# Shared-expert residual in the routing phase: the ALPHA scaling and column reorder of x1 move to the Scalar engine, the PSUM add stays on the Vector engine

A Trainium2 kernel in raw Bass, reviewed for correctness before it was run.

## The reference

~~~python
import math
import jax, jax.numpy as jnp
from jax import lax
import numpy as np
D_MODEL = 1024
BATCH = 1
SEQ = 1024
DEPTH = 1
SSM_GROUP = 16
SSM_GROUPS = 32
SSM_WIDTH = SSM_GROUP * SSM_GROUPS
SSM_STATE = 64
HEAD_DIM = 64
HEADS_PER_GROUP = 8
ATTN_PATTERNS = ((128, 1), (512, 4), (2048, 16))
N_ATTN_GROUPS = 3
ATTN_WIDTH = HEADS_PER_GROUP * HEAD_DIM
QKV_WIDTH = N_ATTN_GROUPS * ATTN_WIDTH
QBLK = 128
IN_WIDTH = SSM_WIDTH + 3 * QKV_WIDTH + 2 * D_MODEL
SPLIT_POINTS = (SSM_WIDTH, SSM_WIDTH + QKV_WIDTH, SSM_WIDTH + 2 * QKV_WIDTH,
                SSM_WIDTH + 3 * QKV_WIDTH, SSM_WIDTH + 3 * QKV_WIDTH + D_MODEL)
N_EXPERTS = 64
TOP_K = 8
N_EXPERT_GROUPS = 8
TOPK_GROUPS = 4
EXPERT_HIDDEN = 256
SHARED_HIDDEN = 256
ROUTED_SCALE = 2.5
DISPATCH_BLK = 128
LN_EPS = 1e-5
DEEPNORM_ALPHA = (2 * DEPTH) ** 0.25
DEEPNORM_BETA = (8 * DEPTH) ** -0.25
kernel_name = "s5_dilated_attn_gated_moe_deepnorm"
def layer_norm(x, g, b):
    xf = x.astype(jnp.float32)
    mu = jnp.mean(xf, axis=-1, keepdims=True)
    var = jnp.mean(jnp.square(xf - mu), axis=-1, keepdims=True)
    y = (xf - mu) * lax.rsqrt(var + LN_EPS) * g.astype(jnp.float32) + b.astype(jnp.float32)
    return y.astype(x.dtype)
def swiglu(x, w_gate, w_up, w_down):
    return (jax.nn.silu(x @ w_gate) * (x @ w_up)) @ w_down
def s5_branch(u, lam_re, lam_im, log_dt, b_re, b_im, c_re, c_im, d_skip, w_glu):
    B, L, _ = u.shape
    f32 = jnp.float32
    lam = lax.complex(lam_re.astype(f32), lam_im.astype(f32))
    dt = jnp.exp(log_dt.astype(f32))[:, None]
    lam_bar = jnp.exp(lam * dt)
    b_bar = ((lam_bar - 1.0) / lam)[:, :, None] * lax.complex(b_re.astype(f32), b_im.astype(f32))
    c = lax.complex(c_re.astype(f32), c_im.astype(f32))
    ug = u.astype(f32).reshape(B, L, SSM_GROUPS, SSM_GROUP)
    bu = jnp.einsum('blgc,gpc->blgp', ug.astype(jnp.complex64), b_bar)
    a = jnp.broadcast_to(lam_bar, (1, L) + lam_bar.shape)
    def combine(e1, e2):
        a1, s1 = e1
        a2, s2 = e2
        return a1 * a2, a2 * s1 + s2
    _, states = lax.associative_scan(combine, (a, bu), axis=1)
    y = jnp.real(jnp.einsum('blgp,gcp->blgc', states, c)) + d_skip.astype(f32) * ug
    y = jax.nn.gelu(y.reshape(B, L, SSM_WIDTH))
    y = y * jax.nn.sigmoid(y @ w_glu.astype(f32))
    return y.astype(u.dtype)
def dilated_window_attention(q, k, v, window, dilation):
    B, L, H, Dh = q.shape
    steps = window // dilation
    n = L // dilation
    nb = -(-n // QBLK)
    pad = nb * QBLK - n
    def to_blocks(t):
        t = t.reshape(B, n, dilation, H, Dh).transpose(0, 2, 3, 1, 4)
        t = jnp.pad(t, ((0, 0), (0, 0), (0, 0), (0, pad), (0, 0)))
        return t.reshape(B, dilation, H, nb, QBLK, Dh)
    def with_prev(t):
        prev = jnp.pad(t, ((0, 0), (0, 0), (0, 0), (1, 0), (0, 0), (0, 0)))[:, :, :, :-1]
        return jnp.concatenate([prev, t], axis=4)
    qb = to_blocks(q)
    kc = with_prev(to_blocks(k))
    vc = with_prev(to_blocks(v))
    s = jnp.einsum('bdhnqc,bdhnkc->bdhnqk', qb, kc).astype(jnp.float32) * (HEAD_DIM ** -0.5)
    qi = jnp.arange(QBLK)[:, None]
    kj = jnp.arange(2 * QBLK)[None, :]
    dist = qi + QBLK - kj
    blk = jnp.arange(nb)[:, None, None]
    allowed = (dist >= 0) & (dist <= steps) & (blk * QBLK + kj - QBLK >= 0)
    s = jnp.where(allowed, s, -jnp.inf)
    m = jnp.max(s, axis=-1, keepdims=True)
    p = jnp.exp(s - m)
    denom = jnp.sum(p, axis=-1)
    o = jnp.einsum('bdhnqk,bdhnkc->bdhnqc', p, vc.astype(jnp.float32)) / denom[..., None]
    lse = m[..., 0] + jnp.log(denom)
    def from_blocks(t):
        t = t.reshape((B, dilation, H, nb * QBLK) + t.shape[5:])[:, :, :, :n]
        t = jnp.moveaxis(t, 3, 1)
        return t.reshape((B, L, H) + t.shape[4:])
    return from_blocks(o), from_blocks(lse)
def token_mixer(x, w_in, b_in, lam_re, lam_im, log_dt, b_re, b_im, c_re, c_im, d_skip,
                w_glu, w_br_ssm, w_br_attn, w_out):
    B, L, _ = x.shape
    proj = x @ w_in + b_in
    u, q, k, v, g_ssm, g_attn = jnp.split(proj, SPLIT_POINTS, axis=-1)
    y_ssm = s5_branch(u, lam_re, lam_im, log_dt, b_re, b_im, c_re, c_im, d_skip, w_glu) @ w_br_ssm
    q = q.reshape(B, L, N_ATTN_GROUPS, HEADS_PER_GROUP, HEAD_DIM)
    k = k.reshape(B, L, N_ATTN_GROUPS, HEADS_PER_GROUP, HEAD_DIM)
    v = v.reshape(B, L, N_ATTN_GROUPS, HEADS_PER_GROUP, HEAD_DIM)
    outs, lses = [], []
    for g, (window, dilation) in enumerate(ATTN_PATTERNS):
        o_g, lse_g = dilated_window_attention(q[:, :, g], k[:, :, g], v[:, :, g], window, dilation)
        outs.append(o_g)
        lses.append(lse_g)
    wts = jax.nn.softmax(jnp.stack(lses, axis=0), axis=0)
    y_attn = jnp.einsum('gblh,gblhc->blhc', wts, jnp.stack(outs, axis=0))
    y_attn = y_attn.reshape(B, L, ATTN_WIDTH).astype(x.dtype) @ w_br_attn
    merged = jax.nn.sigmoid(g_ssm) * y_ssm + jax.nn.sigmoid(g_attn) * y_attn
    return merged @ w_out
def moe_ffn(x, router_w, router_bias, w_gate, w_up, w_down, sh_gate, sh_up, sh_down):
    B, L, D = x.shape
    N = B * L
    x2 = x.reshape(N, D)
    scores = jax.nn.sigmoid((x2 @ router_w).astype(jnp.float32))
    sel = scores + router_bias.astype(jnp.float32)
    grp_score = lax.top_k(sel.reshape(N, N_EXPERT_GROUPS, N_EXPERTS // N_EXPERT_GROUPS), 2)[0].sum(-1)
    _, top_grp = lax.top_k(grp_score, TOPK_GROUPS)
    grp_mask = jax.nn.one_hot(top_grp, N_EXPERT_GROUPS).sum(axis=1) > 0
    expert_mask = jnp.repeat(grp_mask, N_EXPERTS // N_EXPERT_GROUPS, axis=1)
    _, idx = lax.top_k(jnp.where(expert_mask, sel, -jnp.inf), TOP_K)
    gates = jnp.take_along_axis(scores, idx, axis=1)
    gates = gates / jnp.sum(gates, axis=-1, keepdims=True) * ROUTED_SCALE
    nk = N * TOP_K
    flat_e = idx.reshape(nk)
    order = jnp.argsort(flat_e)
    sorted_e = flat_e[order]
    tok = (order // TOP_K).astype(jnp.int32)
    gate_sorted = gates.reshape(nk)[order]
    counts = jnp.bincount(flat_e, length=N_EXPERTS)
    start = jnp.cumsum(counts) - counts
    pad_counts = (counts + DISPATCH_BLK - 1) // DISPATCH_BLK * DISPATCH_BLK
    pad_end = jnp.cumsum(pad_counts)
    pad_start = pad_end - pad_counts
    dest = pad_start[sorted_e] + jnp.arange(nk, dtype=jnp.int32) - start[sorted_e]
    n_rows = nk + N_EXPERTS * DISPATCH_BLK
    n_blocks = n_rows // DISPATCH_BLK
    row_tok = jnp.zeros((n_rows,), jnp.int32).at[dest].set(tok)
    row_gate = jnp.zeros((n_rows,), jnp.float32).at[dest].set(gate_sorted)
    blk_e = jnp.minimum(jnp.searchsorted(pad_end, jnp.arange(n_blocks, dtype=jnp.int32) * DISPATCH_BLK,
                                         side='right'), N_EXPERTS - 1)
    def expert_block(acc, blk):
        e, rows, g = blk
        yb = swiglu(x2[rows], w_gate[e], w_up[e], w_down[e])
        return acc.at[rows].add(yb * g[:, None].astype(x2.dtype)), None
    routed, _ = lax.scan(expert_block, jnp.zeros_like(x2),
                         (blk_e, row_tok.reshape(n_blocks, DISPATCH_BLK),
                          row_gate.reshape(n_blocks, DISPATCH_BLK)))
    shared = swiglu(x2, sh_gate, sh_up, sh_down)
    return (routed + shared).reshape(B, L, D)
def setup_inputs(seed: int = 0) -> dict:
    key = jax.random.key(seed)
    ks = jax.random.split(key, 32)
    f32 = jnp.float32
    nrm = lambda k, shape, scale: jax.random.normal(k, shape, f32) * scale
    Dl = DEPTH
    lam_re = -0.5 + nrm(ks[3], (Dl, SSM_GROUPS, SSM_STATE), 0.01)
    lam_im = math.pi * jnp.arange(SSM_STATE, dtype=f32) + nrm(ks[4], (Dl, SSM_GROUPS, SSM_STATE), 0.01)
    log_dt = jax.random.uniform(ks[5], (Dl, SSM_GROUPS), f32, math.log(1e-3), math.log(1e-1))
    return {
        "x": nrm(ks[0], (BATCH, SEQ, D_MODEL), 1.0),
        "w_in": nrm(ks[1], (Dl, D_MODEL, IN_WIDTH), D_MODEL ** -0.5),
        "b_in": nrm(ks[2], (Dl, IN_WIDTH), 0.02),
        "ssm_lam_re": lam_re,
        "ssm_lam_im": lam_im,
        "ssm_log_dt": log_dt,
        "ssm_b_re": nrm(ks[6], (Dl, SSM_GROUPS, SSM_STATE, SSM_GROUP), (2 * SSM_GROUP) ** -0.5),
        "ssm_b_im": nrm(ks[7], (Dl, SSM_GROUPS, SSM_STATE, SSM_GROUP), (2 * SSM_GROUP) ** -0.5),
        "ssm_c_re": nrm(ks[8], (Dl, SSM_GROUPS, SSM_GROUP, SSM_STATE), (2 * SSM_STATE) ** -0.5),
        "ssm_c_im": nrm(ks[9], (Dl, SSM_GROUPS, SSM_GROUP, SSM_STATE), (2 * SSM_STATE) ** -0.5),
        "ssm_d": nrm(ks[10], (Dl, SSM_GROUPS, SSM_GROUP), 1.0),
        "w_glu": nrm(ks[11], (Dl, SSM_WIDTH, SSM_WIDTH), SSM_WIDTH ** -0.5),
        "w_br_ssm": nrm(ks[12], (Dl, SSM_WIDTH, D_MODEL), SSM_WIDTH ** -0.5 * DEEPNORM_BETA),
        "w_br_attn": nrm(ks[13], (Dl, ATTN_WIDTH, D_MODEL), ATTN_WIDTH ** -0.5 * DEEPNORM_BETA),
        "w_out": nrm(ks[14], (Dl, D_MODEL, D_MODEL), D_MODEL ** -0.5 * DEEPNORM_BETA),
        "ln1_g": 1.0 + nrm(ks[15], (Dl, D_MODEL), 0.02),
        "ln1_b": nrm(ks[16], (Dl, D_MODEL), 0.02),
        "router_w": nrm(ks[17], (Dl, D_MODEL, N_EXPERTS), D_MODEL ** -0.5),
        "router_bias": nrm(ks[18], (Dl, N_EXPERTS), 0.01),
        "exp_w_gate": nrm(ks[19], (Dl, N_EXPERTS, D_MODEL, EXPERT_HIDDEN), D_MODEL ** -0.5),
        "exp_w_up": nrm(ks[20], (Dl, N_EXPERTS, D_MODEL, EXPERT_HIDDEN), D_MODEL ** -0.5),
        "exp_w_down": nrm(ks[21], (Dl, N_EXPERTS, EXPERT_HIDDEN, D_MODEL), EXPERT_HIDDEN ** -0.5 * DEEPNORM_BETA),
        "sh_w_gate": nrm(ks[22], (Dl, D_MODEL, SHARED_HIDDEN), D_MODEL ** -0.5),
        "sh_w_up": nrm(ks[23], (Dl, D_MODEL, SHARED_HIDDEN), D_MODEL ** -0.5),
        "sh_w_down": nrm(ks[24], (Dl, SHARED_HIDDEN, D_MODEL), SHARED_HIDDEN ** -0.5 * DEEPNORM_BETA),
        "ln2_g": 1.0 + nrm(ks[25], (Dl, D_MODEL), 0.02),
        "ln2_b": nrm(ks[26], (Dl, D_MODEL), 0.02),
    }
def reference(x, w_in, b_in, ssm_lam_re, ssm_lam_im, ssm_log_dt, ssm_b_re, ssm_b_im, ssm_c_re, ssm_c_im,
              ssm_d, w_glu, w_br_ssm, w_br_attn, w_out, ln1_g, ln1_b, router_w, router_bias,
              exp_w_gate, exp_w_up, exp_w_down, sh_w_gate, sh_w_up, sh_w_down, ln2_g, ln2_b):
    for l in range(DEPTH):
        mix = token_mixer(x, w_in[l], b_in[l], ssm_lam_re[l], ssm_lam_im[l], ssm_log_dt[l],
                          ssm_b_re[l], ssm_b_im[l], ssm_c_re[l], ssm_c_im[l], ssm_d[l],
                          w_glu[l], w_br_ssm[l], w_br_attn[l], w_out[l])
        x = layer_norm(DEEPNORM_ALPHA * x + mix, ln1_g[l], ln1_b[l])
        ffn = moe_ffn(x, router_w[l], router_bias[l], exp_w_gate[l], exp_w_up[l], exp_w_down[l],
                      sh_w_gate[l], sh_w_up[l], sh_w_down[l])
        x = layer_norm(DEEPNORM_ALPHA * x + ffn, ln2_g[l], ln2_b[l])
    return x
_drawn_inputs = setup_inputs
def setup_inputs(seed=0):
    import zlib
    import numpy as np
    out = dict(_drawn_inputs(seed))
    spreads = {}
    factors = {'b_in': 3.845,
     'ssm_lam_re': 64.0,
     'ssm_lam_im': 25.8,
     'ssm_log_dt': 29.304,
     'ssm_b_re': 33.632,
     'ssm_b_im': 36.944,
     'ssm_c_re': 36.496,
     'ssm_c_im': 34.4,
     'ln2_g': 7.869,
     'ln2_b': 7.862}
    for name, (base, spread) in spreads.items():
        noise = np.random.default_rng([zlib.crc32(name.encode()), seed]).standard_normal(out[name].shape)
        drawn = base * np.exp(spread * noise) if base else spread * noise
        out[name] = __import__('jax').numpy.asarray(drawn.astype(out[name].dtype))
    for name, factor in factors.items():
        out[name] = (out[name] * factor).astype(out[name].dtype)
    return out
~~~

## The kernel before

This version passed the check below.

Parts that the change does not touch are left out, as marked.

~~~python
from contextlib import ExitStack
import numpy as np
import concourse.bass as bass
from concourse import mybir
F32 = mybir.dt.float32
F32R = mybir.dt.float32r
BF16 = mybir.dt.bfloat16
FP16 = mybir.dt.float16
I32 = mybir.dt.int32
ALU = mybir.AluOpType
ACT = mybir.ActivationFunctionType
AX = mybir.AxisListType
P = 128
D = 1024
L = 1024
KD = D // P
NT = L // P
SSM_W, SSM_C, SSM_G, SSM_N = 512, 16, 32, 64
PAIRS = SSM_G // 2
T = 8
NCH = L // T
KP0 = (T - 1) * SSM_C
NG, NH, DH = 3, 8, 64
HP = NH // 2
QKV = NG * NH * DH
IN_W = SSM_W + 3 * QKV + 2 * D
C_Q, C_K, C_V, C_GS, C_GA = SSM_W, SSM_W + QKV, SSM_W + 2 * QKV, SSM_W + 3 * QKV, SSM_W + 3 * QKV + D
NB_COL = IN_W // P
ROW = DH + 2
NE, EH = 64, 256
TOPK = 8
CAP = 160
REST = CAP - P
WIDTHS = (CAP, 152, 144, 136, P, 112, 96)
EMPTY = 2048.0
ITEMS = 192
NEG = -1.0e30
ROUND = 1.5 * 2.0 ** 23
ALPHA = 2.0 ** 0.25
LN_EPS = 1e-5
LO = 2.0 ** -3
# ... lines 42 to 65 left out
class Memory:
# ... lines 67 to 73 left out
    def sb(self, name, shape, dt=F32):
        return self.stack.enter_context(self.nc.sbuf_tensor(name, shape, dt))
    def ps(self, name, shape, dt=F32):
        return self.stack.enter_context(self.nc.psum_tensor(name, shape, dt))
    def sem(self, name):
        self.sems.append(self.nc.alloc_semaphore(name))
# ... lines 80 to 116 left out
SIN = [(-1.0) ** (6 - j) / float(np.prod(np.arange(1.0, 14 - 2 * j))) / 4.0 ** (6 - j) / 2.0 for j in range(7)]
COS = [(-1.0) ** (6 - j) / float(np.prod(np.arange(1.0, 13 - 2 * j))) / 4.0 ** (6 - j) * 2.0 for j in range(7)]
# ... lines 119 to 187 left out
class FirstWeights:
    RAW, WR, TURNS = 3, 2, NG * HP
# ... lines 190 to 212 left out
    def split_hi(self, act):
        act.wait_ge(self.ld_qk, 16)
        act.activation(self.q_hi, self.qk_raw, ACT.Copy, scale=-LO).then_inc(self.hi_made, 1)
    def split_lo(self, dve):
        dve.wait_ge(self.hi_made, 1)
        dve.scalar_tensor_tensor(out=self.q_lo, in0=self.qk_raw, scalar=-LO, in1=self.q_hi.bitcast(F32),
                                 op0=ALU.mult, op1=ALU.subtract).then_inc(self.lo_made, 1)
def mixer_input(nc, m, cst, io, xT_hi, xT_lo, keep, scr, first):
    with ExitStack() as stack:
        a = Memory(nc, stack)
        x_cols = keep["x_cols"]
        RAW, WR = 2, 2
# ... lines 225 to 261 left out
        ordered = m.sem("s5_ordered")
        staged, turned, copied_u, copied_w = m.sem("s5_staged"), m.sem("s5_turned"), m.sem("s5_ut"), m.sem("s5_wt")
        k_done, k_copied, v_done, v_copied = m.sem("s5_k"), m.sem("s5_kc"), m.sem("s5_v"), m.sem("s5_vc")
        stored, kd_ready = m.sem("mi_stored"), m.sem("kd_ready")
# ... lines 266 to 270 left out
        TURNS = SSM_G // 4
# ... lines 272 to 283 left out
        N_PAR, N_LAM = 5, 3
# ... lines 285 to 369 left out
        def opening_pool(pool):
# ... lines 371 to 381 left out
            for it in range(TURNS):
                if it == 0:
                    pool.wait_ge(u_evac, NT)
                elif it >= 2:
                    pool.wait_ge(turned, it - 1)
                pool.tensor_copy(u_stage[:, it % 2, :, :].rearrange("p g (s c) -> p g s c", s=T),
                                 u_tok[:, :, 64 * it:64 * it + 64].rearrange("p s (g c) -> p g s c", g=4)).then_inc(ordered, 1)
# ... lines 389 to 393 left out
        def opening_tensor(pe, fill):
# ... lines 395 to 419 left out
            def turn_stage(it):
# ... lines 421 to 426 left out
                for j in range(4):
                    ins = pe.transpose(ps_wt[it % 2][:, j // 2, j % 2, :], w_stage[:, it % 2, j // 2, j % 2, :], ident[:, :])
                ins.then_inc(turned, 1)
            turn_stage(0)
            for it in range(TURNS):
# ... lines 432 to 455 left out
        def opening_scalar(act):
# ... lines 457 to 462 left out
            def reversed_powers():
                act.wait_ge(pow_ready, 1)
                for n, name in enumerate(("re", "im")):
                    src = par["pow_" + name]
                    act.activation(par["rpow_" + name][:, :, :], src[:, :, T - 1::-1], ACT.Copy).then_inc(rpow_ready, 1)
                    for j in range(2):
                        sign = -1.0 if n and j else 1.0
                        act.activation(par["scan_fac"][:, n, PAIRS * j:PAIRS * j + PAIRS], src[:, :, T], ACT.Copy, scale=sign).then_inc(rpow_ready, 1)
            for k in range(KD):
                high(k)
# ... lines 473 to 487 left out
            def responses(it):
                act.wait_ge(turned, it + 1)
                act.activation(ut_of(it), ps_ut[it % 2], ACT.Copy).then_inc(copied_u, 1)
                if it:
# ... lines 492 to 499 left out
        def opening_vector(dve):
# ... lines 501 to 536 left out
            def stage(it):
                if it >= 2:
                    dve.wait_ge(turned, it - 1)
                J = (P, 2, T, SSM_C)
                for n, (w, part) in enumerate((("re", 0), ("im", 1), ("re", 1), ("im", 0))):
# ... lines 542 to 626 left out
def attention(nc, m, cst, io, xT_hi, xT_lo, keep, scr, first, late, merged, opening, out_first):
    with ExitStack() as stack:
        a = Memory(nc, stack)
        opening_sync, opening_tensor, opening_scalar, opening_vector, opening_pool = opening
        RAW, WR = 3, 2
        NBLK, NU, TURNS = 8, 16, NG * HP
        GU = NU * HP
# ... lines 634 to 670 left out
        HALVES = 2 * HP
        s5_op = first.v_raw[:, :, :].rearrange("p a b -> p (a b)").rearrange("p (j n) -> p j n", j=2)
        PAIR_AT = (7, 15, 19, 23, 27, 31, 33, 36, 38, 41, 44, 46, 49, 51, 53, 55)
        LATE = 16 * (HP - 1)
# ... lines 675 to 786 left out
        def act_split(act, n):
# ... lines 788 to 792 left out
            if h:
                act.wait_ge(proj_done, 4 * (h - 1) + 2 * which + 2)
            act.activation(qk_hi[which], raw_of(n), ACT.Copy, scale=1.0 if which else -LO).then_inc(qk_hi_made, 1)
        def dve_split(dve, n):
            which = n % 2
# ... lines 798 to 887 left out
        EARLY = 3
# ... lines 889 to 915 left out
        def dve_max(dve, w):
# ... lines 917 to 926 left out
            at = ROW * h2 + DH + 1
            dve.tensor_tensor_reduce(out=probs[:, w % 2, 0:n], in0=ps_st[:, w % 2, 0:n], in1=mask, scale=1.0, scalar=-4.0 * NEG,
                                     op0=ALU.add, op1=ALU.min, accum_out=o_stage[:, blk, at:at + 1]).then_inc(m_ready, 1)
        def dve_turned(dve, w):
# ... lines 931 to 971 left out
        def act_exp(act, w):
            h, blk, h2 = unit(w)
            n, at = width(w), ROW * h2 + DH
            act.wait_ge(m_ready, w + 1)
            act.activation(probs[:, w % 2, 0:n], probs[:, w % 2, 0:n], ACT.Exp, scale=-1.0,
                           bias=o_stage[:, blk, at + 1:at + 2],
                           accum_out=o_stage[:, blk, at:at + 1]).then_inc(p_ready, 1)
# ... lines 979 to 1085 left out
        def act_shift(act, n):
            shift, raised, _, _, _, _ = weights(n)
            act.wait_ge(shift_ready, n + 1)
            if n:
                act.wait_ge(wts_ready, n)
            act.activation(raised.rearrange("p b g h -> p (b g h)"), shift.rearrange("p b g h -> p (b g h)"), ACT.Exp, scale=-1.0).then_inc(exp_ready, 1)
        def dve_weights(dve, ch, n):
            hp, half, units = half_of(n)
# ... lines 1094 to 1118 left out
        LAST_ORDER = (0, 1, 2, 3)
        NAMES = ("gs", "ga", "bs", "ba")
        KS, BANK = (KD, KD, 4, 4), (6, 4, 2, 0)
# ... lines 1122 to 1401 left out
        with nc.Block() as block:
# ... lines 1403 to 1489 left out
            def _(pool):
# ... lines 1491 to 1516 left out
                with pool.Fori(1, KD) as j:
                    pool.wait_ge(sig_made[0], 2 * j)
                    pool.wait_ge(sig_made[1], 2 * j)
                    pool.tensor_copy(late.bias[:, :].unsqueeze(2), gate_bias[:, :, bass.ds(j, 1)]).then_inc(gate_bias_ready, 1)
def by_row(t):
    return t.rearrange("p (q k) -> p q k", k=KD)
def by_chunk(t):
    return t.rearrange("p (k q) -> p q k", k=KD)
class ItemRows:
    def __init__(self, m, merged, scr, act):
# ... lines 1527 to 1546 left out
        self.rest_gathered = [m.sem("rest_gathered_0"), m.sem("rest_gathered_1")]
        self.acc_out = [m.sem(f"acc_out{j}") for j in range(4)]
        self.patterns, self.sel_ready, self.sums_done, self.idx_made, self.pool_held = (
            m.sem("it_" + n) for n in ("patterns", "sel", "sums", "idx", "pool_held"))
# ... lines 1551 to 1614 left out
def project_and_route(nc, m, cst, io, merged, it, scr, out_first):
    with ExitStack() as stack:
# ... lines 1617 to 1626 left out
        x1_of = lambda s: x1[s % 4]
        acc, back = [x_in[0], x_in[1], x_in[2], x_in[3]], [x1[0], x1[1], sh_raw[:, 0, :], sh_raw[:, 1, :]]
        acc_at = lambda i: (0, 1, 2, 3, 2, 3, 0, 1)[i]
        SHARES = (4, 5, 0, 1, 2, 3, 6, 7)
        slot_at = lambda i: (0, 1, 2, 3)[i % 4]
        logits_T = x_in[0][0:NE, :]
        part_w = lambda t, i: t[:, 2 * i:2 * i + 2, :].rearrange("p a b -> p (a b)").rearrange("p (k n) -> p k n", k=KD)
# ... lines 1634 to 1644 left out
        SUM, NEG_MEAN, SQUARES, ROOT, SCALE, EPS = range(6)
        cell = lambda s, j: agg[:, s, j:j + 1]
        W = (P, NT, NE)
# ... lines 1648 to 1654 left out
        top8 = a.sb("rt_top8", [P, NT, 8])
        low8 = a.sb("rt_low8", [P, 8, 8])
        tot = a.sb("rt_tot", [P, 2, NT])
        mask = a.sb("rt_mask", [P, NT, NE], BF16)
        tri, ones = a.sb("rt_tri", [P, P], BF16), a.sb("rt_ones", [P, P], BF16)
        onesf, trif = a.sb("rt_onesf", [NE, P]), a.sb("rt_trif", [NE, NE])
        slot_n, ecol = a.sb("rt_slot", [P, P]), a.sb("rt_ecol", [NE, P])
        cnt = a.sb("rt_cnt", [NE, 4])
        NX = (L - 1) // CAP
        over, big, place = a.sb("rt_over", [NE, NX]), a.sb("rt_big", [NE, NX]), a.sb("rt_place", [NE, NX])
        NC = len(WIDTHS)
        at_most, kind, where, piece_n = a.sb("rt_at_most", [NE, NC + 1]), a.sb("rt_kind", [NE, NC + 2]), a.sb("rt_where", [NE, NC + 3]), a.sb("rt_piece", [NE, NX])
        onehot = w_raw[0:NE, 0, 0:(NX + 1) * P].rearrange("p (j n) -> p j n", j=NX + 1)
        base_w = a.sb("rt_base_w", [NE, NX + 1, P])
        sizes, upto, pairs = (a.sb("rt_" + n, [P, NC]) for n in ("sizes", "upto", "pairs"))
        zero = a.sb("rt_zero", [P, D // 4])
        ps = a.ps("ps_wo", [P, 4, 2, 512])
        ps_t, ps_l = ps[:, 2], ps[:, 3]
        ps_s = ps[:, 0:2].rearrange("p a b c -> p (a b) c")
        ps_r = ps_t[:, 0, :].rearrange("p (s e) -> p s e", s=NT)
        ps_pos, ps_cnt, ps_tab, ps_it = ps_l[:, 1, :], ps_l[:, 0, 0:32], ps_t[:, 1, :], ps_t[:, 0, 0:16]
        mh, ml, wh, wl, ld_w = out_first.mh, out_first.ml, out_first.wh, out_first.wl, out_first.ld_w
        names = ("done", "read", "eps", "summed", "centred", "squared", "root", "ready",
                 "ld_rows", "turned", "x_hi", "x_lo", "ld_r", "ld_b", "ld_d", "r_hi", "r_lo", "sh_hi", "sh_lo",
                 "logits_done", "logits_copied", "r_done", "score", "mask", "pos_done", "cnt_done", "over", "place_done",
                 "place_ready", "tab_done", "tab_ready", "gates", "pieces", "gu_done", "silu", "h", "h_hi", "h_lo", "dn_done", "acc",
                 "zeros", "zeros_out", "rt_patterns", "dve_ch", "pool_ch", "dve_idx")
        (done, read, eps_ready, summed, centred, squared, root, ready,
         ld_rows, turned, x_hi_made, x_lo_made, ld_r, ld_b, ld_d, r_hi_made, r_lo_made, sh_hi_made, sh_lo_made,
         logits_done, logits_copied, r_done, score_ready, mask_ready, pos_done, cnt_done, over_ready, place_done,
         place_ready, tab_done, tab_ready, gates_ready, pieces_made, gu_done, silu_made, h_made, h_hi_made, h_lo_made, dn_done, acc_ready,
         zeros_ready, zeros_out, pat_ready, dve_sem, pool_sem, dve_idx_sem) = (m.sem("pr_" + n) for n in names)
        ld_x = [m.sem(f"ld_x_in{j}") for j in range(4)]
        ld_sh = [m.sem("ld_sh0"), m.sem("ld_sh1")]
        stored = [m.sem(f"x1_stored{j}") for j in range(4)]
        ld_back = [m.sem(f"ld_x1_{j}") for j in range(4)]
        acc_out = it.acc_out
        it.shares = acc_ready
        ident = cst["ident"]
        tokens_of = lambda t: t.rearrange("p (t s) -> p s t", s=NT)
        tiles_of = lambda t: t.rearrange("p (s t) -> p s t", s=NT)
        x_d = io["x"][0].rearrange("(p s) d -> p s d", s=NT)
        x1_d = scr["x1"][0:L, :].rearrange("(p s) d -> p s d", s=NT)
        acc_d = scr["acc"][0:L, :].rearrange("(p s) d -> p s d", s=NT)
        wo_d = io["w_out"][0].rearrange("(j p) n -> p j n", p=P)
        by_k = lambda n: io[n][0].rearrange("(q k) n -> q k n", k=KD)
        def routing_sync(sp):
            def load_x(s):
                sp.dma_start(rows(s), x_d[:, s, :]).then_inc(ld_x[slot_of[s]], 16)
            for j in range(KD):
                if j >= 2:
                    sp.wait_ge(wl, j - 1)
                if j:
                    sp.dma_start(w_raw[:, j % 2, :], wo_d[:, j, :]).then_inc(ld_w[j % 2], 16)
                if j == 1:
                    sp.dma_start(r_raw[:, :, :], by_k("router_w")).then_inc(ld_r, 16)
                    sp.dma_start(bias[:, :], io["router_bias"].broadcast_to((P, NE))).then_inc(ld_b, 16)
                    sp.dma_start(raw[0], by_k("sh_w_gate")).then_inc(ld_sh[0], 16)
                    for t, src in ((gain, io["ln1_g"]), (shift, io["ln1_b"])):
                        sp.dma_start(t[:, :], src.broadcast_to((P, D))).then_inc(ld_rows, 16)
            sp.wait_ge(ml, KD)
            for s in (0, 1):
                load_x(s)
            sp.wait_ge(wl, KD)
            for s in (2, 3):
                load_x(s)
            for s in range(NT):
                sp.wait_ge(ready, s + 1)
                sp.dma_start(x1_d[:, s, :], x1_of(s)).then_inc(stored[s % 4], 16)
                if s in (0, 1):
                    load_x(s + 4)
                if s == 2:
                    sp.wait_ge(zeros_ready, 1)
                    for lo_row, n in ((L, P), (L + P, REST)):
                        for t in ("x1", "acc"):
                            sp.dma_start(scr[t][lo_row:lo_row + n, :].rearrange("p (a c) -> p a c", a=4),
                                         zero[0:n, :].unsqueeze(1).broadcast_to((n, 4, D // 4))).then_inc(zeros_out, 16)
# ... lines 1732 to 1737 left out
            def load_back(i):
                sp.wait_ge(stored[SHARES[i] % 4], 16 * (1 + SHARES[i] // 4))
                sp.dma_start(back[slot_at(i)], x1_d[:, SHARES[i], :]).then_inc(ld_back[slot_at(i)], 16)
            sp.wait_ge(sh_lo_made, 3)
            for i in (2, 3):
# ... lines 1743 to 1746 left out
            for i in range(NT):
                sp.wait_ge(acc_ready, i + 1)
                sp.dma_start(acc_d[:, SHARES[i], :], acc[acc_at(i)]).then_inc(acc_out[acc_at(i)], 16)
                if i < 4:
                    load_back(i + 4)
# ... lines 1752 to 1755 left out
            for j in (2, 3):
                sp.wait_ge(acc_out[j], 32)
        def routing_pool(pool):
            ch = Chain(pool, pool_sem)
# ... lines 1760 to 1786 left out
            for n in range(3):
                ch.do(pool.tensor_copy(piece(n), rest[n]))
                if n < 2:
                    ch.do(pool.tensor_tensor(rest[n + 1], rest[n], piece(n), ALU.subtract))
            pool.sem_inc(pieces_made, 1)
            for j in range(4):
                it.hold(pool, stored[j], 32)
# ... lines 1794 to 1797 left out
        def routing_tensor(pe):
# ... lines 1799 to 1811 left out
            def turn_rows(n):
# ... lines 1813 to 1819 left out
                for j in range(4):
                    ins = pe.transpose(ps_t[:, n % 2, P * j:P * j + P], x1_of(s)[:, 512 * half + P * j:512 * half + P * j + P], ident[:, :])
                ins.then_inc(turned, 1)
            def logits(half):
                pe.wait_ge(x_lo_made, 8 * half + 8)
# ... lines 1825 to 1832 left out
            def gate_up(n, which=(0, 1)):
# ... lines 1834 to 1838 left out
                for w in which:
                    pe.wait_ge(sh_lo_made, w + 1)
                    for k in range(KD):
                        ins = mm3(pe, ps_s[:, 2 * (n % 2) + w, :], hi[w][:, k, P * c:P * c + P], lo[w][:, k, P * c:P * c + P],
                                  act_hi[:, k, cols], act_lo[:, k, cols], k == 0, k == KD - 1)
                if 1 in which:
                    ins.then_inc(gu_done, 1)
            def down(s):
                if s >= 2:
                    pe.wait_ge(acc_ready, s - 1)
                tile = slice(P * SHARES[s], P * SHARES[s] + P)
                for half in range(2):
                    for c in range(2):
                        ins = mm3(pe, ps_s[:, 2 * (s % 2) + half, :], h_hi[:, c, tile], h_lo[:, c, tile],
                                  d_hi[:, c, 512 * half:512 * half + 512], d_lo[:, c, 512 * half:512 * half + 512], c == 0, c == 1)
                ins.then_inc(dn_done, 1)
# ... lines 1855 to 1908 left out
        def routing_scalar(act):
# ... lines 1910 to 1922 left out
            def statistics(s):
# ... lines 1924 to 1927 left out
                act.wait_ge(summed, s + 1)
                act.activation(cell(s, NEG_MEAN), cell(s, SUM), ACT.Copy, scale=-1.0 / D).then_inc(centred, 1)
                act.wait_ge(centred, s + 1)
                act.activation(junk[:, :], rows(s), ACT.Square, bias=cell(s, NEG_MEAN), accum_out=cell(s, SQUARES)).then_inc(squared, 1)
                act.wait_ge(squared, s + 1)
                act.activation(cell(s, ROOT), cell(s, SQUARES), ACT.Sqrt, bias=cell(0, EPS), scale=1.0 / D).then_inc(root, 1)
            def rows_hi(s):
                for n in (2 * s, 2 * s + 1):
                    act.wait_ge(turned, n + 1)
                    if n == 0:
                        act.wait_ge(done, 4)
                    act.activation(act_hi[:, 4 * (n % 2):4 * (n % 2) + 4, P * s:P * s + P],
                                   ps_t[:, n % 2, :].rearrange("p (k t) -> p k t", k=4), ACT.Copy).then_inc(x_hi_made, 1)
            def split_hi(w, out, src, sem):
                act.wait_ge(sem, 16)
                act.activation(out, src, ACT.Copy).then_inc(sh_hi_made, 1)
            for s in range(4):
                statistics(s)
            rows_hi(0)
            rows_hi(1)
            statistics(4)
            rows_hi(2)
            rows_hi(3)
            statistics(5)
            rows_hi(4)
            statistics(6)
            split_hi(0, hi[0], raw[0], ld_sh[0])
            rows_hi(5)
            statistics(7)
            rows_hi(6)
            act.wait_ge(logits_done, 1)
            act.wait_ge(centred, NT)
            act.wait_ge(ready, 7)
            act.activation(logits_T[:, 0:512], ps_l[0:NE, 0, :], ACT.Copy).then_inc(logits_copied, 1)
            rows_hi(7)
            split_hi(1, hi[1], raw[1], ld_sh[1])
            act.wait_ge(logits_done, 2)
            act.activation(logits_T[:, 512:1024], ps_l[0:NE, 1, :], ACT.Copy).then_inc(logits_copied, 1)
            act.wait_ge(r_done, 1)
            for j in range(4):
                act.wait_ge(stored[j], 32)
            act.activation(score, ps_r, ACT.Sigmoid).then_inc(score_ready, 1)
            for n in range(4):
                act.wait_ge(gu_done, n + 1)
                if n:
                    act.wait_ge(h_made, n)
                act.activation(silu[:, :], ps_s[:, 2 * (n % 2), :], ACT.Silu).then_inc(silu_made, 1)
                if n == 0:
                    split_hi(2, d_hi, d_raw, ld_d)
                act.wait_ge(h_made, n + 1)
                act.activation(h_hi[:, n // 2, 512 * (n % 2):512 * (n % 2) + 512], h[:, :], ACT.Copy).then_inc(h_hi_made, 1)
        def routing_vector(dve):
            ch, chi = Chain(dve, dve_sem), Chain(dve, dve_idx_sem)
            tt, ts = dve.tensor_tensor, dve.tensor_scalar
            dve.memset(cell(0, EPS), LN_EPS).then_inc(eps_ready, 1)
            for j in range(1, KD):
                dve.wait_ge(mh, j + 1)
                tt(tiles_of(act_lo[:, j, :]), tokens_of(merged[:, j, :]), tiles_of(act_hi[:, j, :]).bitcast(F32), ALU.subtract).then_inc(ml, 1)
                if j == 4:
                    dve.tensor_copy(w_lo[:, 0, :], out_first.w_lo).then_inc(out_first.lo_home, 1)
                dve.wait_ge(wh, j + 1)
                tt(w_lo[:, j, :], w_raw[:, j % 2, :], w_hi[:, j, :].bitcast(F32), ALU.subtract).then_inc(wl, 1)
            dve.wait_ge(r_hi_made, 1)
            tt(r_lo[:, :, :], r_raw[:, :, :], r_hi[:, :, :].bitcast(F32), ALU.subtract).then_inc(r_lo_made, 1)
            def residual(s):
                dve.wait_ge(ld_x[slot_of[s]], 16 * (1 + slot_of[:s].count(slot_of[s])))
                dve.wait_ge(done, s + 1)
                pair = s if s < 4 else s % 2
                dve.scalar_tensor_tensor(out=rows(s), in0=rows(s), scalar=ALPHA, in1=ps[:, pair].rearrange("p h n -> p (h n)"),
                                         op0=ALU.mult, op1=ALU.add).then_inc(read, 1)
            def normal(s):
                dve.wait_ge(centred, s + 1)
                if s == 0:
                    dve.wait_ge(ld_rows, 32)
                dve.wait_ge(squared, s + 1)
                ch(dve.scalar_tensor_tensor(out=rows(s), in0=rows(s), scalar=cell(s, NEG_MEAN), in1=gain[:, :], op0=ALU.add, op1=ALU.mult))
                dve.wait_ge(root, s + 1)
                ch.do(dve.reciprocal(cell(s, SCALE), cell(s, ROOT)))
                if s >= 4:
                    dve.wait_ge(stored[s % 4], 16)
                    dve.wait_ge(turned, 2 * (s - 4) + 2)
                dve.scalar_tensor_tensor(out=by_chunk(x1_of(s)), in0=by_row(rows(s)), scalar=cell(s, SCALE), in1=by_row(shift[:, :]),
                                         op0=ALU.mult, op1=ALU.add).then_inc(ready, 1)
            def rows_lo(s):
                for n in (2 * s, 2 * s + 1):
                    dve.wait_ge(x_hi_made, n + 1)
                    out = lambda t: t[:, 4 * (n % 2):4 * (n % 2) + 4, P * s:P * s + P]
                    tt(out(act_lo), ps_t[:, n % 2, :].rearrange("p (k t) -> p k t", k=4), out(act_hi).bitcast(F32),
                       ALU.subtract).then_inc(x_lo_made, 1)
            def split_lo(w, out, src, high):
# ... lines 2018 to 2045 left out
            def share(n):
                dve.wait_ge(silu_made, n + 1)
                if n:
                    dve.wait_ge(h_hi_made, n)
                    dve.wait_ge(h_lo_made, n)
                tt(h[:, :], silu[:, :], ps_s[:, 2 * (n % 2) + 1, :], ALU.mult).then_inc(h_made, 1)
                dve.wait_ge(h_hi_made, n + 1)
                cols = slice(512 * (n % 2), 512 * (n % 2) + 512)
# ... lines 2054 to 2064 left out
            G = (P, NT, 8, 8)
# ... lines 2066 to 2116 left out
            ch.do(tt(sizes[:, last:NC], sizes[:, last:NC], total[:, NC + 1:NC + 2], ALU.add))
            ch.do(dve.tensor_copy(upto[:, :], sizes[:, :]))
            for n in range(1, NC):
                ch.do(tt(upto[:, n:n + 1], upto[:, n:n + 1], upto[:, n - 1:n], ALU.add))
            ch(ts(pairs[:, :], upto[:, :], 0.5, 0.25, ALU.mult, ALU.add))
            ch.do(tt(where[:, 0:NC], upto[0:NE, :], sizes[0:NE, :], ALU.subtract))
            ch(ts(pairs[:, :], pairs[:, :], ROUND, -ROUND, ALU.add, ALU.add))
            ch.do(tt(where[:, NC + 1:NC + 2], where[:, last:NC], total[0:NE, last:NC], ALU.add))
            ch(tt(where[:, 0:NC], where[:, 0:NC], rank[:, 0:NC], ALU.add))
            ch(tt(where[:, NC + 1:NC + 2], where[:, NC + 1:NC + 2], rank[:, NC + 1:NC + 2], ALU.add))
            ch.do(dve.tensor_copy(where[:, NC:NC + 1], total[0:NE, 0:1]))
            ch(tt(where[:, NC:NC + 1], where[:, NC:NC + 1], rank[:, NC:NC + 1], ALU.add))
            ch(ts(pairs[:, 0:1], pairs[:, 0:1], 1.0, 0.0, ALU.max, ALU.add))
            ch.do(tt(where[:, 0:NC], where[:, 0:NC], kind[:, 0:NC], ALU.mult))
            ch(tt(where[:, NC:NC + 1], where[:, NC:NC + 1], where[:, NC + 1:NC + 2], ALU.subtract))
            ch.do(dve.tensor_reduce(where[:, NC + 2:NC + 3], where[:, 0:NC], AX.X, ALU.add))
            for n in range(1, NC):
                ch.do(dve.scalar_tensor_tensor(out=pairs[:, n:n + 1], in0=pairs[:, n - 1:n], scalar=2.0 if n == last else 1.0,
                                               in1=pairs[:, n:n + 1], op0=ALU.add, op1=ALU.max))
            ch.do(ts(place[:, :], piece_n[:, :], where[:, NC:NC + 1], None, ALU.add))
            ch(tt(place[:, :], place[:, :], big[:, :], ALU.mult))
            ch(dve.tensor_copy(it.loops[0:1, 0:last], pairs[0:1, 0:last]))
            ch.do(ts(it.loops[0:1, last:NC], pairs[0:1, last:NC], -1.0, 0.0, ALU.add, ALU.add))
            ch(ts(place[:, :], place[:, :], where[:, NC + 1:NC + 2], None, ALU.add))
            ch(ts(it.item_base[:, P:ITEMS], slot_n[:, 0:ITEMS - P], 0.0, EMPTY, ALU.mult, ALU.add))
            ch(ts(onehot[:, 0, :], slot_n[0:NE, :], where[:, NC + 2:NC + 3], None, ALU.is_equal))
            ch.sync()
            for j in range(NX):
                ch(ts(onehot[:, j + 1, :], slot_n[0:NE, :], place[:, j:j + 1], over[:, j:j + 1], ALU.is_equal, ALU.mult))
            ch.sync()
            dve.sem_inc(place_ready, 1)
            share(3)
            dve.wait_ge(tab_done, 1)
            ch(dve.tensor_copy(it.item_e[:, 0:P], ps_tab[0:1, 0:P]))
            ch.do(ts(it.item_base[:, 0:P], ps_tab[:, P:2 * P], EMPTY, 0.0, ALU.add, ALU.add))
            dve.sem_inc(tab_ready, 1)
            def add_share(s):
                dve.wait_ge(dn_done, s + 1)
                if s < 2:
                    dve.wait_ge(turned, 2 * NT)
                else:
                    dve.wait_ge(ld_back[slot_at(s)], 16 * (s // 4 + (1 if slot_at(s) >= 2 else 0)))
                if s >= 4:
                    dve.wait_ge(acc_out[acc_at(s)], 16)
                dve.scalar_tensor_tensor(out=by_row(acc[acc_at(s)]), in0=by_chunk(back[slot_at(s)]), scalar=ALPHA,
                                         in1=by_row(ps_s[:, 2 * (s % 2):2 * (s % 2) + 2, :].rearrange("p h n -> p (h n)")),
                                         op0=ALU.mult, op1=ALU.add).then_inc(acc_ready, 1)
            dve.wait_ge(it.patterns, 1)
            dve.wait_ge(pieces_made, 1)
            it.select(dve, chi, 0, CAP)
            add_share(0)
            add_share(1)
            it.indices(dve, chi, ps_it, 0, 0)
            it.select(dve, chi, 1, CAP)
            add_share(2)
            add_share(3)
            it.indices(dve, chi, ps_it, 1, 1)
            it.select(dve, chi, 2, CAP)
            for s in range(4, NT):
                add_share(s)
        return routing_sync, routing_tensor, routing_scalar, routing_vector, routing_pool
def load_weights(sp, io, it, n, j, which):
    e = sp.value_load(it.item_e[0:1, bass.ds(n, 1)], min_val=0, max_val=NE - 1)
    src = [io["exp_w_gate"][0].rearrange("e (q k) n -> q e (k n)", k=KD), io["exp_w_up"][0].rearrange("e (q k) n -> q e (k n)", k=KD)]
    for w in range(2):
        if w in which:
            sp.dma_start(it.raw[j][w].unsqueeze(1), src[w][:, bass.ds(e, 1), :]).then_inc(it.ld[j][w], 16)
    if 2 in which:
        sp.dma_start(it.raw[j][2].unsqueeze(1), io["exp_w_down"][0].rearrange("e (p c) n -> p e (c n)", c=2)[:, bass.ds(e, 1), :]).then_inc(it.ld[j][2], 16)
def experts(nc, m, cst, io, scr, it, ln2, merged, out, routing):
    with ExitStack() as stack:
        a = Memory(nc, stack)
        QD = D // 4
        GATE, UP, DOWN = range(3)
        routing_sync, routing_tensor, routing_scalar, routing_vector, routing_pool = routing
        raw, x_main, x_rest, idx, gate_new, ld, gathered = it.raw, it.x_main, it.x_rest, it.idx, it.gate_new, it.ld, it.gathered
        hi = [a.sb(f"w_hi_{j}", [P, 2048], F32R) for j in range(2)]
        lo = [a.sb(f"w_lo_{j}", [P, 2048], F32R) for j in range(2)]
        xT = a.sb("xe", [P, KD, CAP])
        silu, h = a.sb("e_silu", [P, 2, CAP]), a.sb("e_h", [P, 2, CAP])
        h_hi, h_lo = a.sb("e_h_hi", [P, 2, P], F32R), a.sb("e_h_lo", [P, 2, P], F32R)
        y_main = [a.sb(f"y_main_{j}", [P, D]) for j in range(2)]
        y_rest = [a.sb(f"y_rest_{j}", [P, QD]) for j in range(2)]
        gate = [a.sb(f"gate_{j}", [P, 2]) for j in range(2)]
        out_idx = [a.sb(f"out_idx_{j}", [P, 2], I32) for j in range(2)]
# ... lines 2202 to 2204 left out
        ps_it = ps_t[:, 2 * P:2 * P + 16]
        (hi_made, lo_made, gu_done, silu_made, h_ready, h_hi_made, h_made, turned, x_by_act, x_by_dve, y_done, y_evac, idx_kept, dve_idx_sem) = (
            a.sem("ex_" + n) for n in
            ("hi", "lo", "gu", "silu", "h", "h_hi", "h_lo", "turned", "x_act", "x_dve", "y_done", "y_evac", "idx_kept", "dve_idx"))
        rest_done, rest_evac, rest_turned, rest_by_act = (a.sem("ex_rest_" + n) for n in ("done", "evac", "turned", "by_act"))
        scattered = [a.sem("scattered_0"), a.sem("scattered_1")]
        rest_out = [a.sem("rest_out_0"), a.sem("rest_out_1")]
# ... lines 2212 to 2216 left out
        by_quarter = lambda t: t.rearrange("t (q c) -> (t q) c", q=4)
        acc_rows = (scr["acc"], by_quarter(scr["acc"]))
        w3 = lambda t: t.rearrange("p (k n) -> p k n", k=KD)
        d3 = lambda t: t.rearrange("p (c n) -> p c n", c=2)
# ... lines 2221 to 2226 left out
        RESTS = [width for width in WIDTHS if width > P]
# ... lines 2228 to 2230 left out
        with nc.Block() as block:
# ... lines 2232 to 2260 left out
            def _(pool):
# ... lines 2262 to 2264 left out
                def turn(n, j, width, ahead2, pair, rests):
                    rows = min(width, P)
                    if ahead2:
                        hold(turned, 2 * n + 2)
                        if width > P:
                            hold(rest_turned, n + 1)
# ... lines 2271 to 2282 left out
                for s in range(4):
                    hold(it.acc_out[s], 32)
                kinds, rest_pairs, pairs = classes(pool)
                for width, first, end in kinds:
# ... lines 2287 to 2295 left out
            def _(pe):
                routing_tensor(pe)
                def turn_rows(j, uses, width):
                    rows = min(width, P)
                    pe.wait_ge(gathered[j], 16 * uses)
                    for b in range(2):
                        for k in range(4):
                            ins = pe.transpose(ps_gu[:, b, P * k:P * k + rows], x_main[j][0:rows, 512 * b + P * k:512 * b + P * k + P], ident[0:rows, 0:rows])
                        ins.then_inc(turned, 1)
                    if width > P:
                        pe.wait_ge(it.rest_gathered[j], 16 * uses)
# ... lines 2307 to 2360 left out
            def _(act):
# ... lines 2362 to 2366 left out
                def rows_in(n, width):
                    act.wait_ge(turned, 2 * n + 1)
                    out, in_ = rows_piece(0, min(width, P))
                    act.activation(out, in_, ACT.Copy).then_inc(x_by_act, 1)
# ... lines 2371 to 2374 left out
                def turn(n, j, width, ahead1, pair, rests):
# ... lines 2376 to 2385 left out
                    if width > P:
                        act.wait_ge(rest_out[j], 16 * pair)
                        act.wait_ge(rest_done, n + 1)
                        act.activation(y_rest[j][:, :], ps_y[:, 2, 0:QD], ACT.Copy, scale=gate[j][:, 1:2]).then_inc(rest_evac, 1)
                    for half in range(2):
                        act.wait_ge(y_done, 2 * n + half + 1)
                        act.activation(y_main[j][0:rows, 512 * half:512 * half + 512], ps_y[0:rows, half, :], ACT.Copy,
                                       scale=gate[j][0:rows, 0:1]).then_inc(y_evac, 1)
                rows_in(0, CAP)
                split_hi(0, 1)
# ... lines 2396 to 2404 left out
            def _(dve):
# ... lines 2406 to 2413 left out
                def rows_in(n, width):
                    dve.wait_ge(turned, 2 * n + 2)
                    out, in_ = rows_piece(1, min(width, P))
                    dve.tensor_copy(out, in_).then_inc(x_by_dve, 1)
# ... lines 2418 to 2461 left out
class OutputNorm:
    def __init__(self, m, merged, junk, scr, ln2, out):
# ... lines 2464 to 2466 left out
        self.eps_ready, self.first_var, self.summed, self.centred, self.squared, self.root, self.ready, self.stored, self.dve_sem = (
            m.sem("ln2_" + n) for n in ("eps", "first_var", "summed", "centred", "squared", "root", "ready", "stored", "dve_ch"))
        self.acc_d = scr["acc"][0:L, :].rearrange("(p s) d -> p s d", s=NT)
        self.out_d = out[0].rearrange("(p s) d -> p s d", s=NT)
    SUM, NEG_MEAN, SQUARES, ROOT, SCALE, EPS = range(6)
# ... lines 2472 to 2481 left out
    def statistics(self, act):
# ... lines 2483 to 2489 left out
        def centre(s):
            act.wait_ge(self.summed, s)
            act.activation(part(s, self.NEG_MEAN), part(s, self.SUM), ACT.Copy, scale=-1.0 / D).then_inc(self.centred, 1)
        def squares(s):
            act.wait_ge(self.centred, s)
            act.activation(junk, rows[:, s, :], ACT.Square, bias=part(s, self.NEG_MEAN), accum_out=part(s, self.SQUARES)).then_inc(self.squared, 1)
        def root_of(s):
            if s:
                act.wait_ge(self.squared, s)
                act.activation(part(s, self.ROOT), part(s, self.SQUARES), ACT.Sqrt, bias=part(0, self.EPS), scale=1.0 / D).then_inc(self.root, 1)
            else:
                act.wait_ge(self.first_var, 1)
# ... lines 2502 to 2558 left out
def kernel(**inputs):
# ... lines 2560 to 2563 left out
    for name, value in inputs.items():
# ... lines 2565 to 2576 left out
        io[name] = nc.dram_tensor("in_" + name, arr.shape, mybir.dt.from_np(arr.dtype), kind="ExternalInput").ap()
    columns = {"x_cols": np.ascontiguousarray(np.asarray(inputs["x"]).reshape(L, P, KD).transpose(2, 1, 0)),
               "b_in_cols": np.ascontiguousarray(np.asarray(inputs["b_in"]).reshape(NB_COL, P).T)}
    for name, arr in columns.items():
        arrays["in_" + name] = arr
        io[name] = nc.dram_tensor("in_" + name, arr.shape, mybir.dt.from_np(arr.dtype), kind="ExternalInput").ap()
    out = nc.dram_tensor("out_0", (1, L, D), F32, kind="ExternalOutput").ap()
    scr = {"c_op": nc.dram_tensor("scr_c_op", (P, 2 * PAIRS, 2 * P), F32).ap(),
           "k_op": nc.dram_tensor("scr_k_op", (P, SSM_G, P), F32).ap(),
           "k_pad": nc.dram_tensor("scr_k_pad", (SSM_C, SSM_G, KP0 + P), F32).ap(),
           "att": nc.dram_tensor("scr_att", (NG - 1, L, NH * ROW), F32).ap(),
           "y": nc.dram_tensor("scr_y", (L, NH * DH), F32).ap(),
           "x1": nc.dram_tensor("scr_x1", (L + CAP, D), F32).ap(),
           "acc": nc.dram_tensor("scr_acc", (L + CAP, D), F32).ap()}
# ... lines 2591 to 2594 left out
~~~

## The change

The Vector engine is the busy engine late in routing, and each `add_share` there read x1 with a large stride, scaled it and added two PSUM banks in one `scalar_tensor_tensor`. This version has the otherwise idle Scalar engine write `ALPHA * x1`, reordered from chunk order to row order, into the `acc` slot ahead of time. The Vector engine then adds the PSUM result in place with a contiguous `tensor_tensor`. A new semaphore, `x1_scaled`, hands each slot from Scalar to Vector, and the waits that protected the x1 read and the `acc` reuse move to the Scalar engine.

~~~diff
--- before.py
+++ after.py
@@ -1689,8 +1689,9 @@
         stored = [m.sem(f"x1_stored{j}") for j in range(4)]
         ld_back = [m.sem(f"ld_x1_{j}") for j in range(4)]
         acc_out = it.acc_out
         it.shares = acc_ready
+        x1_scaled = m.sem("pr_x1_scaled")
         ident = cst["ident"]
         tokens_of = lambda t: t.rearrange("p (t s) -> p s t", s=NT)
         tiles_of = lambda t: t.rearrange("p (s t) -> p s t", s=NT)
         x_d = io["x"][0].rearrange("(p s) d -> p s d", s=NT)
@@ -1975,8 +1976,17 @@
                 if n == 0:
                     split_hi(2, d_hi, d_raw, ld_d)
                 act.wait_ge(h_made, n + 1)
                 act.activation(h_hi[:, n // 2, 512 * (n % 2):512 * (n % 2) + 512], h[:, :], ACT.Copy).then_inc(h_hi_made, 1)
+            act.wait_ge(pieces_made, 1)
+            for s in range(NT):
+                if s < 2:
+                    act.wait_ge(turned, 2 * NT)
+                else:
+                    act.wait_ge(ld_back[slot_at(s)], 16 * (s // 4 + (1 if slot_at(s) >= 2 else 0)))
+                if s >= 4:
+                    act.wait_ge(acc_out[acc_at(s)], 16)
+                act.activation(by_row(acc[acc_at(s)]), by_chunk(back[slot_at(s)]), ACT.Copy, scale=ALPHA).then_inc(x1_scaled, 1)
         def routing_vector(dve):
             ch, chi = Chain(dve, dve_sem), Chain(dve, dve_idx_sem)
             tt, ts = dve.tensor_tensor, dve.tensor_scalar
             dve.memset(cell(0, EPS), LN_EPS).then_inc(eps_ready, 1)
@@ -2151,17 +2161,11 @@
             ch.do(ts(it.item_base[:, 0:P], ps_tab[:, P:2 * P], EMPTY, 0.0, ALU.add, ALU.add))
             dve.sem_inc(tab_ready, 1)
             def add_share(s):
                 dve.wait_ge(dn_done, s + 1)
-                if s < 2:
-                    dve.wait_ge(turned, 2 * NT)
-                else:
-                    dve.wait_ge(ld_back[slot_at(s)], 16 * (s // 4 + (1 if slot_at(s) >= 2 else 0)))
-                if s >= 4:
-                    dve.wait_ge(acc_out[acc_at(s)], 16)
-                dve.scalar_tensor_tensor(out=by_row(acc[acc_at(s)]), in0=by_chunk(back[slot_at(s)]), scalar=ALPHA,
-                                         in1=by_row(ps_s[:, 2 * (s % 2):2 * (s % 2) + 2, :].rearrange("p h n -> p (h n)")),
-                                         op0=ALU.mult, op1=ALU.add).then_inc(acc_ready, 1)
+                dve.wait_ge(x1_scaled, s + 1)
+                dve.tensor_tensor(acc[acc_at(s)], acc[acc_at(s)], ps_s[:, 2 * (s % 2):2 * (s % 2) + 2, :].rearrange("p h n -> p (h n)"),
+                                  ALU.add).then_inc(acc_ready, 1)
             dve.wait_ge(it.patterns, 1)
             dve.wait_ge(pieces_made, 1)
             it.select(dve, chi, 0, CAP)
             add_share(0)
~~~

## The check

The check is the build for the chip, then a run in the instruction-level simulator with its race detector on. The run must end, and the outputs must be finite and agree with the reference within bounds. The ways it can end:

A. it passes
B. a data race: two accesses to the same memory (SBUF, PSUM or DRAM) that nothing orders, a PSUM bank conflict among them
C. a semaphore race: a wait that different increments can meet, or an increment or clear that is not ordered with a wait and can change what the wait sees
D. deadlock or hang: instructions wait on each other for ever, whether the build finds the cycle, the simulator stops, or the run times out
E. NaN or inf turns up in an output or on the way
F. wrong values: finite, but they differ from the reference by more than the check allows
G. a read of memory that was never written or still holds another tile's data, or an access out of bounds
H. the build refuses the kernel: no space, an operand or instruction that the hardware rules do not allow, or a check of the builder such as low-precision accumulation
I. the chip stops the program with an error

## The review, before the run

**Values and layout.** The old instruction computed `acc[q*8+k] = ALPHA*back[k*128+q] + ps[q*8+k]`. The new activation writes `by_row(acc)` from `by_chunk(back)`, which is the same permutation. The add then uses plain column order on `acc` and on `"p h n -> p (h n)"`, 1024 columns each. Multiply then add still rounds twice in fp32. Only `in1` is in PSUM, and the argument order matches `tt(h[:, :], silu[:, :], ps_s..., ALU.mult)`.

**Scalar to Vector on `acc`.** `act.activation(...).then_inc(x1_scaled, 1)` runs eight times in order. `add_share(s)` waits `x1_scaled, s + 1`. There is one incrementer, so no count is ambiguous.

**Reads of `back`.**
- Shares 0 and 1 read x1[0] and x1[1], holding tiles 4 and 5. `act.wait_ge(turned, 2 * NT)` implies all eight `ready`, through the transposes.
- Shares 2 and 3 need `ld_back[2]` and `ld_back[3]` at 16.
- Shares 4 and 5 need `ld_back[0]` and `ld_back[1]` at 16.
- Shares 6 and 7 need 32 on slots 2 and 3.
- The reload into slot i waits `acc_ready, i + 1`. That add waited for `x1_scaled` i+1, so the Scalar read has finished.

**Reuse of `acc`.** Shares 4 to 7 use slots 2, 3, 0, 1 and wait for 16 on that slot's `acc_out`. The second store on a slot needs `acc_ready` of the later share, hence its `x1_scaled`, so it cannot satisfy this wait early.

**Earlier contents of x_in (least trusted place).** Scalar now writes all four slots without waiting for `dn_done` or for `select`. The old order came from Vector program order.
- `logits_T` is x_in[0]. Scalar waited `r_done` before the sigmoid, so the Tensor engine's reads are finished.
- Residual and norm rows are finished by the `turned` wait.
- Vector routing temporaries are the real question, because some declarations are not shown. Scalar reaches the new loop only after `act.wait_ge(h_made, 4)`. `share(3)` stands after `place_ready`, so all earlier Vector routing work has ended.
- Pool's reads of `rest` are closed by `act.wait_ge(pieces_made, 1)`, incremented after the last `ch.do`.
- After `share(3)`, Vector touches `item_e`, `item_base` and the selections. `select(1)` already ran after slots 0 and 1 were overwritten, and `select(2)` after slots 2 and 3, so lasting select inputs cannot live there.
- `h_hi`, `h_lo` and the down weights are still needed by later `down` calls after `acc` is written in the old code, so they cannot alias x_in. Gate and up weights are done at `gu_done` 4. `h` and `silu` are indexed like tensors of their own.

**Later reuse by expert buffers.** Anything formerly ordered after `add_share(s)` is also after the Scalar operation, through `x1_scaled`.

**Deadlock.** Besides `pieces_made`, Scalar shares 0 and 1 need only `turned`, and shares 2 and 3 need only loads issued after `sh_lo_made` 3, before the store loop.
- Share 4 needs `acc_ready` 1 and 3; share 5 needs 2 and 4.
- Share 6 needs 3 and 1; share 7 needs 4 and 2.
- Each `acc_ready` k needs only `x1_scaled` k. All of these are smaller counts, so there is no cycle.
- The next Scalar work, `rows_in(0, CAP)`, already waited for the Tensor engine to leave `routing_tensor`, whose `down(7)` needs `acc_ready` 6. Holding Scalar here therefore withholds nothing that the shares need.

**Same-engine hazards.** The Trainium skill's VectorE page says pipeline drain does not make same-engine read-after-write safe. Here the producer is another engine and its completion is waited on. Scalar's two writes to one slot are separated by the store's semaphore.

**PSUM.** `down(s)` still waits `acc_ready, s - 1`, and `add_share` still waits `dn_done, s + 1`. Bank use is unchanged.

**Build.** One more semaphore is allocated. The total is not visible and the core has 256, so a small risk remains. Strided fp32 activations with a constant scale are ordinary.

Chances: A 87%, B 6%, C 1%, D 2%, E 0.5%, F 1%, G 0.5%, H 1.5%, I 0.5%.

Forecast: A

## The result

The version failed with a data race.

~~~text
RaceCondition: Single-core race (core 0)
WRITE(wo_raw) without proper synchronization with prior op READ(wo_raw) which is PE instruction #5161, but this WRITE is only synchronized with PE instructions through #5153.
Prior Instruction I-11975 :  PE Matmult out=[dt.float32@ps_wo_set+2688:[[4096, 128], [1, 128]]] in=[dt.float32@wo_raw_set:[[2048, 64], [1, 128]], dt.float32@rt_base_w_set:[[896, 64], [1, 128]]] start_tensor_calc=True stop_tensor_calc=False tile_size=(64, 128) tile_position=(0, 0) 
Current Instruction I-14002 : ACT Activation wait:S[ld_x1_2]>=16 out=[dt.float32@wo_raw_set:[[2048, 128], [1, 1024]]] in=[dt.float32@sh_raw_set:[[2048, 128], [1, 128], [128, 8]], 0, 1.189207115002721, 0] func=ActivationFunctionType.Copy  update:S[pr_x1_scaled]++1
~~~

## The repair

A later version passed the same check. Against the failing version:

~~~diff
--- before.py
+++ after.py
@@ -1971,18 +1971,19 @@
             for n in range(4):
                 act.wait_ge(gu_done, n + 1)
                 if n:
                     act.wait_ge(h_made, n)
                 act.activation(silu[:, :], ps_s[:, 2 * (n % 2), :], ACT.Silu).then_inc(silu_made, 1)
                 if n == 0:
                     split_hi(2, d_hi, d_raw, ld_d)
                 act.wait_ge(h_made, n + 1)
                 act.activation(h_hi[:, n // 2, 512 * (n % 2):512 * (n % 2) + 512], h[:, :], ACT.Copy).then_inc(h_hi_made, 1)
+            act.wait_ge(tab_ready, 1)
             act.wait_ge(pieces_made, 1)
             for s in range(NT):
                 if s < 2:
                     act.wait_ge(turned, 2 * NT)
                 else:
                     act.wait_ge(ld_back[slot_at(s)], 16 * (s // 4 + (1 if slot_at(s) >= 2 else 0)))
                 if s >= 4:
                     act.wait_ge(acc_out[acc_at(s)], 16)
                 act.activation(by_row(acc[acc_at(s)]), by_chunk(back[slot_at(s)]), ACT.Copy, scale=ALPHA).then_inc(x1_scaled, 1)
~~~

## Why

The fault is a second tenant of the `acc` slots that the moved waits do not cover: `onehot`, which the Tensor engine still reads.

The printed code places it: `onehot = w_raw[0:NE, 0, 0:(NX + 1) * P]...`. `NX = (L - 1) // CAP` is 1023 // 160 = 6, so `onehot` takes columns 0 to 895 of the first 1024-column half of `w_raw`, on partitions 0 to 63. The 896 in the message's `rt_base_w_set:[[896, 64], [1, 128]]` is the matching row of `base_w`.

**The write.**
- The message's Activation waits `S[ld_x1_2]>=16`. `ld_back[2]` carries that name. Only trips s = 2 and s = 6 use slot 2, and 16 * (s // 4 + 1) is 16 at s = 2 and 32 at s = 6. The write is therefore trip s = 2.
- Its input starts at offset 0 of `sh_raw`, which is `back[2]`. Its output is `acc[acc_at(2)]`, which is `x_in[2]`.
- The message prints that output as `wo_raw_set:[[2048, 128], [1, 1024]]`, so `x_in[2]` is the half that holds `onehot`.

**The read.**
- It is a matmul into `ps_wo_set+2688`. `ps_t` starts at 2048, `ps_tab` 512 further, and column `P` another 128 further, which gives 2688. That is `ps_tab[:, P:2 * P]`, the item-base table.
- Its operands, `wo_raw` and `rt_base_w` on 64 partitions, fit `onehot` and `base_w`.

**The missing order.** In Vector program order the steps are:
1. write `onehot`
2. `dve.sem_inc(place_ready, 1)`
3. `share(3)`
4. `dve.wait_ge(tab_done, 1)`
5. copy the tables out and `dve.sem_inc(tab_ready, 1)`
6. the `add_share` calls

Before the change, the Vector engine wrote the slot in step 6, behind `tab_done`. The Scalar engine now writes it, and its last link to the Vector engine is `h_made` at 4, set inside step 3. That proves `onehot` has been written. It does not prove that the Tensor engine has read it. `turned`, `pieces_made` and `ld_back[2]` do not supply that proof either: the tool finds the write ordered with PE only through #5153, while the read is #5161. Which instruction #5153 is remains open.

**The repair.** Its single added line, `act.wait_ge(tab_ready, 1)`, restores the lost edge. In the printed code `tab_ready` is raised after the Vector engine has passed `tab_done` and issued the copies out of `ps_tab`. This is a real ordering, and the repaired version passed the same race check. The lines that increment `tab_done` are not printed.

Standing ahead of the loop, the wait holds back all eight trips. The reported conflict needs it only from s = 2, since s = 4 rewrites the same slot and comes later on the same engine. A wait placed just before trip 2, or a wait on `tab_done` itself, might also do (not run). Whether s = 0 and s = 1 had conflicts of their own is not settled, because the message shown names one conflict.

The new `tensor_tensor`, the layout of the activation and `x1_scaled` have no part in the fault.

## On a chip

It could do harm on a chip: the Trainium skill's architecture overview says the engines run in parallel and are ordered only by semaphores, so the Scalar engine could overwrite `onehot` with scaled x1 before the table matmuls read it, and the item table could then be wrong. How often the timing would allow it is not shown; in practice the two earlier activations and the loads may hide it.

## The review in hindsight

The review singled out the right place, "Earlier contents of x_in (least trusted place)", and the right kind of tenant, then closed it with "`share(3)` stands after `place_ready`, so all earlier Vector routing work has ended." That is true of the Vector engine's writes. It assumed that a temporary is dead once its writer is done. `place_ready` is, by its place in the code, the handoff to a reader on another engine (the line that waits for it is not printed), so it marks the earliest start of the Tensor engine's reads, not their end.

Printed lines could have shown this. `onehot = w_raw[0:NE, 0, ...]` puts the temporary in a borrowed buffer. The definition of `x_in` is left out, but `sp.wait_ge(wl, KD)` before `load_x(2)` and `load_x(3)` hints that those slots lie in `w_raw`, whose reads `wl` counts. Above all, `dve.wait_ge(tab_done, 1)` stood between `share(3)` and every `add_share`, and nothing in the Scalar loop stands for it.

The review checked the waits that had moved out of the old `add_share`. It noted that "The old order came from Vector program order", but it did not list the waits that program order had passed on the way. The Tensor engine's reads were considered for `logits_T`, the gate and up weights and the operands of `down`, but not for the routing temporaries. The forecast was A, with B at 6%.

## What to carry to other kernels

When a write moves from one engine to another, the waits written beside it may be only part of its protection: every wait earlier in the old engine's program also stood before it. List those waits and show for each one how the new engine inherits it or why the moved write does not need it. For a buffer with several tenants, find the last reader of each earlier tenant on every engine; a ready signal from the writer does not show that the reader has finished.
